# Gate-phase Winograd operand sums: first-row blocks summed on the Pool engine during the last mixer tile, with the Scalar and Vector gate prologues reordered

A Trainium2 kernel in raw Bass, reviewed for correctness before it was run.

## The reference

~~~python
import jax, jax.numpy as jnp
from jax import lax
import numpy as np
D_MODEL = 1024
BATCH = 1
SEQ = 1024
DEPTH = 1
HEAD_DIM = 64
FOX_HEADS = 8
DIL_GROUPS = ((128, 1), (512, 4), (2048, 16))
DIL_HEADS_PER_GROUP = 4
DIL_HEADS = DIL_HEADS_PER_GROUP * len(DIL_GROUPS)
D_FF = 4 * D_MODEL
ROPE_THETA = 500000.0
ROPE_DIM = HEAD_DIM // 4
Q_BLOCK = 128
EPS = 1e-6
NEG_INF = -1e30
FOX_W = FOX_HEADS * HEAD_DIM
DIL_W = DIL_HEADS * HEAD_DIM
DIL_OUT_W = DIL_HEADS_PER_GROUP * HEAD_DIM
IN_SPLIT_SIZES = (FOX_W, FOX_W, FOX_W, FOX_HEADS, DIL_W, DIL_W, DIL_W, D_MODEL, D_MODEL)
D_IN = sum(IN_SPLIT_SIZES)
kernel_name = 'hybrid_fox_dilated_gated_block'
def _rms_norm(x, g):
    xf = x.astype(jnp.float32)
    y = xf * lax.rsqrt(jnp.mean(xf * xf, axis=-1, keepdims=True) + EPS)
    return (y * g.astype(jnp.float32)).astype(x.dtype)
def _partial_rope(x, positions):
    half = ROPE_DIM // 2
    inv_freq = jnp.power(jnp.float32(ROPE_THETA), -jnp.arange(half, dtype=jnp.float32) * 2.0 / ROPE_DIM)
    ang = positions.astype(jnp.float32)[:, None] * inv_freq[None, :]
    cos = jnp.cos(ang)[None, :, None, :]
    sin = jnp.sin(ang)[None, :, None, :]
    xf = x.astype(jnp.float32)
    x1 = xf[..., :half]
    x2 = xf[..., half:ROPE_DIM]
    out = jnp.concatenate([x1 * cos - x2 * sin, x2 * cos + x1 * sin, xf[..., ROPE_DIM:]], axis=-1)
    return out.astype(x.dtype)
def _fox_attention(q, k, v, log_f):
    B, S, H, D = q.shape
    nb = S // Q_BLOCK
    scale = D ** -0.5
    F = jnp.cumsum(log_f, axis=1)
    F_k = jnp.transpose(F, (0, 2, 1))[:, :, None, :]
    k_pos = jnp.arange(S)
    q_blocks = jnp.swapaxes(q.reshape(B, nb, Q_BLOCK, H, D), 0, 1)
    F_blocks = jnp.swapaxes(F.reshape(B, nb, Q_BLOCK, H), 0, 1)
    def one_block(args):
        q_blk, F_blk, i = args
        s = jnp.einsum('bqhd,bkhd->bhqk', q_blk, k, preferred_element_type=jnp.float32) * scale
        s = s + jnp.transpose(F_blk, (0, 2, 1))[..., None] - F_k
        q_pos = i * Q_BLOCK + jnp.arange(Q_BLOCK)
        mask = k_pos[None, :] <= q_pos[:, None]
        s = jnp.where(mask[None, None], s, NEG_INF)
        p = jax.nn.softmax(s, axis=-1)
        return jnp.einsum('bhqk,bkhd->bqhd', p.astype(v.dtype), v)
    out = lax.map(one_block, (q_blocks, F_blocks, jnp.arange(nb)))
    return jnp.swapaxes(out, 0, 1).reshape(B, S, H, D)
def _dilated_group(q, k, v, window, dilation):
    B, S, H, D = q.shape
    L = S // dilation
    W = window // dilation
    blk = W
    Lp = -(-L // blk) * blk
    nb = Lp // blk
    N = B * dilation
    scale = D ** -0.5
    def to_sub(t):
        t = jnp.transpose(t.reshape(B, L, dilation, H, D), (0, 2, 1, 3, 4)).reshape(N, L, H, D)
        t = jnp.pad(t, ((0, 0), (0, Lp - L), (0, 0), (0, 0)))
        return t.reshape(N, nb, blk, H, D)
    def with_prev(t):
        prev = jnp.pad(t[:, :-1], ((0, 0), (1, 0), (0, 0), (0, 0), (0, 0)))
        return jnp.concatenate([prev, t], axis=2)
    qs = to_sub(q)
    k2 = with_prev(to_sub(k))
    v2 = with_prev(to_sub(v))
    s = jnp.einsum('nbqhd,nbkhd->nbhqk', qs, k2, preferred_element_type=jnp.float32) * scale
    a = jnp.arange(blk)
    kk = jnp.arange(2 * blk)
    bidx = jnp.arange(nb)
    diff = blk + a[:, None] - kk[None, :]
    key_idx = bidx[:, None] * blk - blk + kk[None, :]
    mask = ((diff >= 0) & (diff <= W))[None, :, :] & (key_idx >= 0)[:, None, :]
    s = jnp.where(mask[None, :, None], s, NEG_INF)
    m = jnp.max(s, axis=-1, keepdims=True)
    p = jnp.exp(s - m)
    denom = jnp.sum(p, axis=-1, keepdims=True)
    lse = (m + jnp.log(denom))[..., 0]
    out = jnp.einsum('nbhqk,nbkhd->nbqhd', (p / denom).astype(v.dtype), v2)
    out = out.reshape(N, Lp, H, D)[:, :L]
    out = jnp.transpose(out.reshape(B, dilation, L, H, D), (0, 2, 1, 3, 4)).reshape(B, S, H, D)
    lse = jnp.transpose(lse, (0, 1, 3, 2)).reshape(N, Lp, H)[:, :L]
    lse = jnp.transpose(lse.reshape(B, dilation, L, H), (0, 2, 1, 3)).reshape(B, S, H)
    return out, lse
def _dilated_mixture(q, k, v):
    outs, lses = [], []
    for g, (window, dilation) in enumerate(DIL_GROUPS):
        sl = slice(g * DIL_HEADS_PER_GROUP, (g + 1) * DIL_HEADS_PER_GROUP)
        o, lse = _dilated_group(q[:, :, sl], k[:, :, sl], v[:, :, sl], window, dilation)
        outs.append(o)
        lses.append(lse)
    outs = jnp.stack(outs, axis=0)
    alpha = jax.nn.softmax(jnp.stack(lses, axis=0), axis=0)
    return jnp.sum(alpha[..., None].astype(outs.dtype) * outs, axis=0)
def setup_inputs(seed: int = 0) -> dict:
    key = jax.random.key(seed)
    ks = jax.random.split(key, 12)
    f32 = jnp.float32
    def nrm(k, shape, fan_in):
        return jax.random.normal(k, shape, f32) * (fan_in ** -0.5)
    return {
        'x': jax.random.normal(ks[0], (BATCH, SEQ, D_MODEL), f32),
        'norm_attn_g': 1.0 + 0.02 * jax.random.normal(ks[1], (DEPTH, D_MODEL), f32),
        'w_in': nrm(ks[2], (DEPTH, D_MODEL, D_IN), D_MODEL),
        'b_forget': 2.0 + 0.5 * jax.random.normal(ks[3], (DEPTH, FOX_HEADS), f32),
        'w_branch_a': nrm(ks[4], (DEPTH, FOX_W, D_MODEL), FOX_W),
        'w_branch_b': nrm(ks[5], (DEPTH, DIL_OUT_W, D_MODEL), DIL_OUT_W),
        'w_out': nrm(ks[6], (DEPTH, D_MODEL, D_MODEL), D_MODEL),
        'norm_mlp_g': 1.0 + 0.02 * jax.random.normal(ks[7], (DEPTH, D_MODEL), f32),
        'w_up': nrm(ks[8], (DEPTH, D_MODEL, D_FF), D_MODEL),
        'w_down': nrm(ks[9], (DEPTH, D_FF, D_MODEL), D_FF),
        'norm_final_g': 1.0 + 0.02 * jax.random.normal(ks[10], (D_MODEL,), f32),
    }
def reference(x, norm_attn_g, w_in, b_forget, w_branch_a, w_branch_b, w_out,
              norm_mlp_g, w_up, w_down, norm_final_g):
    B, S, _ = x.shape
    positions = jnp.arange(S)
    split_points = [int(v) for v in np.cumsum(IN_SPLIT_SIZES)[:-1]]
    for l in range(DEPTH):
        h = _rms_norm(x, norm_attn_g[l])
        proj = h @ w_in[l]
        qa, ka, va, fa, qb, kb, vb, ga, gb = jnp.split(proj, split_points, axis=-1)
        log_f = jax.nn.log_sigmoid(fa.astype(jnp.float32) + b_forget[l].astype(jnp.float32))
        oa = _fox_attention(qa.reshape(B, S, FOX_HEADS, HEAD_DIM),
                            ka.reshape(B, S, FOX_HEADS, HEAD_DIM),
                            va.reshape(B, S, FOX_HEADS, HEAD_DIM), log_f)
        qb = _partial_rope(qb.reshape(B, S, DIL_HEADS, HEAD_DIM), positions)
        kb = _partial_rope(kb.reshape(B, S, DIL_HEADS, HEAD_DIM), positions)
        ob = _dilated_mixture(qb, kb, vb.reshape(B, S, DIL_HEADS, HEAD_DIM))
        ya = oa.reshape(B, S, FOX_W) @ w_branch_a[l]
        yb = ob.reshape(B, S, DIL_OUT_W) @ w_branch_b[l]
        mixed = jax.nn.sigmoid(ga) * ya + jax.nn.sigmoid(gb) * yb
        x = x + mixed @ w_out[l]
        h = _rms_norm(x, norm_mlp_g[l])
        x = x + jnp.square(jax.nn.relu(h @ w_up[l])) @ w_down[l]
    return _rms_norm(x, norm_final_g)
_drawn_inputs = setup_inputs
def setup_inputs(seed=0):
    import zlib
    import numpy as np
    out = dict(_drawn_inputs(seed))
    spreads = {}
    factors = {'norm_attn_g': 6.822, 'norm_mlp_g': 8.932, 'norm_final_g': 8.483}
    for name, (base, spread) in spreads.items():
        noise = np.random.default_rng([zlib.crc32(name.encode()), seed]).standard_normal(out[name].shape)
        drawn = base * np.exp(spread * noise) if base else spread * noise
        out[name] = __import__('jax').numpy.asarray(drawn.astype(out[name].dtype))
    for name, factor in factors.items():
        out[name] = (out[name] * factor).astype(out[name].dtype)
    return out
~~~

## The kernel before

This version passed the check below.

Parts that the change does not touch are left out, as marked.

~~~python
from contextlib import ExitStack
import concourse.bass as bass
from concourse import mybir
ALU = mybir.AluOpType
ACT = mybir.ActivationFunctionType
BF16 = mybir.dt.bfloat16
F32 = mybir.dt.float32
F32R = mybir.dt.float32r
AX_X = mybir.AxisListType.X
P = 128
D = 1024
S = 1024
KC = D // P
HD = 64
HALF = 512
EPS = 1e-6
BIG = 1e30
FOX_HEADS = 8
FOX_W = FOX_HEADS * HD
DILATIONS = (1, 4, 16)
DIL_W = 4 * HD * len(DILATIONS)
COL_FA = 3 * FOX_W
COL_QB = COL_FA + FOX_HEADS
COL_KB = COL_QB + DIL_W
COL_VB = COL_KB + DIL_W
COL_GA = COL_VB + DIL_W
COL_GB = COL_GA + D
QSCALE = float(HD) ** -0.5
FMAX = 3.0e38
FF_BLOCKS = 8
N_DIL = 2 * len(DILATIONS)
N_FOX = FOX_HEADS // 2
N_GATE = KC
CH0 = 1
CH_BR = CH0 + 3 * (N_DIL + N_FOX) + 4
CH_OUT = CH_BR + N_GATE
STEPS = 16
BLOCKS = STEPS // 2
MIX = N_DIL + N_FOX
UP = 16
OUT_ORDER = (0, 4, 1, 5, 2, 6, 3, 7)
NB = UP + 32
# ... lines 43 to 56 left out
NG = 6
# ... lines 58 to 64 left out
G_PRODUCT = {x: i + 1 for i, x in enumerate(x for n in range(NG + 1) for x in gate_products(n))}
G_FORMS = [(0, 0), (0, 1), (0, 2), (1, 0), (1, 1)]
for _n in range(1, NG):
    G_FORMS += [x for x in ((_n + 1, 0), (_n, 2), (_n + 1, 1)) if x[0] < NG]
G_FORM = {x: i + 1 for i, x in enumerate(G_FORMS)}
def gate_sigmoids(n):
    if n == 0:
        return [(0, "11")]
    if n == NG:
        return [(n - 2, "12"), (n - 1, "22"), (n - 1, "21"), (n - 1, "12")]
    return [x for x in ((n - 1, "22"), (n - 2, "12"), (n - 1, "21"), (n, "11")) if x[0] >= 0]
G_SIG = {x: 4 + i + 1 for i, x in enumerate(x for n in range(NG + 1) for x in gate_sigmoids(n))}
G_SLOT = {"11": (0, 0), "21": (1, 1), "22": (2, 2), "12": (3, 4)}
GATE_STORES = (6, 6, 6, 3, 3, 1, 1, 2)
T_ORDER = ("t2", "t1", "t3", "t4")
T_FORM = {x: i + 1 for i, x in enumerate(T_ORDER)}
T_OPS = 8
N_HALF = 3 * (6 + 4) + 2
def gate_slot(q, what):
    return G_SLOT[what][q % 2]
def form_of(n):
    return n if n < UP else UP + (n - UP) // 2
N_FORM = form_of(NB - 1) + 1
def last_use(u, j):
    return PRODUCT[u if u < UP else 2 * u - UP + 1, j]
PRODUCT = {x: len(G_PRODUCT) + i + 1 for i, x in enumerate(x for n in range(NB + 1) for x in block_products(n))}
A_FORMS = [(0, 0), (0, 1), (0, 2), (1, 0), (1, 1)]
for _n in range(1, UP):
    A_FORMS += [(_n + 1, 0), (_n, 2), (_n + 1, 1)]
A_FORMS += [(UP, 2)] + [(u, b) for u in range(UP + 1, N_FORM) for b in range(3)]
A_FORM = {x: len(G_FORM) + i + 1 for i, x in enumerate(A_FORMS)}
H_FORMS = [(w, k) for k in range(3) for w in ("b11", "b21", "t2")]
H_FORMS += [("b11", 3), ("t13", 0), ("t13", 1), ("t13", 2), ("b21", 3), ("t2", 3), ("t13", 3), ("t4b", 0), ("t4b", 1),
            ("t4b", 2), ("t4b", 3)]
H_FORM = {x: len(T_FORM) + i + 1 for i, x in enumerate(H_FORMS)}
Y_ORDER = (4, 5, 6, 7, 0, 1, 2, 3)
Y_POOL = (2, 5)
D_ORDER = (P1, P6, P2, P5, P7, P4, P3)
D_FORM = {(c, j): 7 * c + i + 1 for c in range(8) for i, j in enumerate(D_ORDER)}
FINAL = [x for n in range(NB - 4, NB + 1) for x in ((n - 1, "22"), (n - 1, "12"), (n - 1, "21"), (n, "11"))
# ... lines 105 to 130 left out
WIDE_ORDER = ((2, 0), (0, 0), (2, 1), (0, 1), (1, 0), (1, 1))
SUM_ORDER = ((0, 0), (0, 1), (1, 0), (1, 1))
WEIGH_STEPS = {(N_DIL, 2): 0, (N_DIL, 3): 1, (N_DIL, 8): 2, (N_DIL, 9): 3, (N_DIL + 1, 5): 4, (N_DIL + 1, 8): 5}
SUM_STEPS = {(N_DIL, 3): 0, (N_DIL, 10): 1, (N_DIL + 1, 6): 2, (N_DIL + 1, 13): 3}
SECOND_BANK = {N_DIL: (N_DIL + 1, 4), N_DIL + 1: (N_DIL + 2, 3), N_DIL + 2: (N_DIL + 3, 2), N_DIL + 3: (N_DIL + 4, 0)}
HI_STEPS = {(N_DIL, 5): 24, (N_DIL, 11): 25, (N_DIL + 1, 2): 26, (N_DIL + 1, 8): 27, (N_DIL + 1, 13): 28,
            (N_DIL + 2, 4): 29, (N_DIL + 2, 10): 30, (N_DIL + 3, 2): 31, (N_DIL + 3, 9): 32}
LO_STEPS = {(N_DIL, 6): (24, 0), (N_DIL, 7): (24, 1), (N_DIL, 13): (25, 0), (N_DIL, 14): (25, 1),
# ... lines 139 to 141 left out
K_HI_STEPS = {N_DIL: (3, 4), N_DIL + 1: (6, 10), N_DIL + 2: (6, 8)}
K_LO_STEPS = {N_DIL: (4, 5), N_DIL + 1: (11, 12), N_DIL + 2: (9, 10)}
ROTATE_OPS = {3: (0,), 4: (1,), 5: (2, 3), 6: (4, 5), 7: (6, 7), 9: (8,), 10: (9,), 11: (10, 11),
# ... lines 145 to 191 left out
def build(nc, x, g_attn, w_in, b_forget, w_branch, w_out, g_mlp, w_up, w_down, g_final, rope, f_rows, r_rows, m_rows, a_rows, x_mid, hidden, sg, out):
# ... lines 193 to 199 left out
    with ExitStack() as ctx:
        def sb(name, shape, dt):
            return ctx.enter_context(nc.sbuf_tensor(name, shape, dt))
        def sem(name):
            return ctx.enter_context(nc.semaphore(name))
# ... lines 205 to 220 left out
        HI_KB = ((184, 192, 200), (154, 158, 162))
        LO_KB = ((188, 196, 206), (144, 180, 148))
        a_hi_t = [[at(f"a_hi{s}_{b}", [P, 2 + b // 2, HALF], F32R, HI_KB[s][b]) for b in range(3)] for s in range(2)]
        a_lo_t = [[at(f"a_lo{s}_{b}", [P, 2 + b // 2, HALF], F32R, LO_KB[s][b]) for b in range(3)] for s in range(2)]
        a_raw_t = [[at(f"a_raw{s}_{b}", [P, 2 + b // 2, HALF], F32, LO_KB[s][b]) for b in range(3)] for s in range(2)]
        spare = [at(f"spare{i}", [P, 3, HALF], F32, 168 + 6 * i) for i in range(2)]
        FORM_KB = (64, 80, 96, 0, 16, 32, 48)
        dn_b = [at(f"dn_b{j}", [P, 2, 2, 2, HALF], F32R, FORM_KB[j]) for j in range(7)]
        dn_raw = [at(f"dn_raw{j}", [P, 2, 2, 2, HALF], F32, FORM_KB[j]) for j in range(7)]
        f_sq = at("f_sq", [P, 4, HALF], F32, FORM_KB[P1])
        f_acc = at("f_acc", [P, 1024], F32, FORM_KB[P6])
        f_g = at("f_g", [P, 1024], F32, FORM_KB[P6] + 4)
        y_tile = [at(f"y{i}", [P, 1024], F32, FORM_KB[(P2, P5, P7, P4)[i // 2]] + 4 * (i % 2))[:] for i in range(8)]
        gt_b = [at(f"gt_b{j}", [P, 2, 4, HALF], F32R, 64 + 16 * j) for j in range(3)]
        gt_raw = [at(f"gt_raw{j}", [P, 2, 4, HALF], F32, 64 + 16 * j) for j in range(3)]
        t1_raw = at("t1_raw", [P, 4, HALF], F32, 128)
        stage4 = at("stage4", [P, 4, HALF], F32, 128)
        stage5 = sb("stage5", [P, HALF], F32)
        inv_last = at("inv_last", [P, 1024], F32, 206)
        gate_old = at("gate_old", [P, 1024], F32, 180)
        raw_b = [at(f"raw_b{i}", [P, 768], F32, 168 + 3 * i) for i in range(2)]
        wsp_b = [at(f"wsp_b{i}", [P, 2, 768], F32R, 184 + 6 * i) for i in range(2)]
        sgl = [at(f"sgl{i}", [P, 2, 1024], F32, 196 + 8 * i) for i in range(2)]
        ident = sb("ident", [P, P], F32)
        ident_b = sb("ident_b", [P, P], BF16)
        diag_b = sb("diag_b", [P, P], BF16)
        dil_bias = sb("dil_bias", [P, 3, P], F32)
        mean_w = sb("mean_w", [P, P], F32)
        st_rows = sb("st_rows", [P, len(DILATIONS) * P], F32)
# ... lines 250 to 261 left out
        PS = [ctx.enter_context(nc.psum_tensor(f"ps{i}", [P, 1024], F32)) for i in range(4)]
# ... lines 263 to 349 left out
        def ga_block(q, what):
            if what in ("a11", "a12"):
                return a_raw_t[q % 2][0][:, ("a11", "a12").index(what), :]
            if what in ("s2", "s1"):
                return a_raw_t[q % 2][1][:, ("s2", "s1").index(what), :]
            return spare[q % 2][:, {"a21": 0, "s3": 0, "a22": 1, "s4": 2}[what], :]
        og = keep[:, 0:6144].rearrange("p (g c) -> p g c", g=3)
        ob = keep[:, 6144:8192]
        def dil_out(g, pair):
            return (og[:, g, :] if g < 2 else ob)[:, pair * 1024:(pair + 1) * 1024]
        kp = keep[:, :].rearrange("p (k c) -> p k c", k=KC)
        gate0 = (tmp[:, 4, :], tmp[:, 2, :])
        def x_tile(i):
            return keep[:, i * 1024:(i + 1) * 1024]
        forget = [x_tile(i)[0:FOX_HEADS] for i in range(4, 8)]
        left, right = slice(0, HALF), slice(HALF, 2 * HALF)
        def ps_bank(i):
            return PS[i // 2][:, (i % 2) * HALF:(i % 2 + 1) * HALF]
        def bank_a(q):
            return ps_bank(q % 2)
        def bank_c(q):
            return ps_bank(2 + q % 4)
        def bank_b(q):
            return ps_bank(6 + q % 2 if q < UP else 6)
        def bank_e(q):
# ... lines 375 to 451 left out
        inv_stored = sem("inv_stored")
        inv_in = sem("inv_in")
        norm_ok = sem("norm_ok")
        stat_t = sem("stat_t")
        stat_out = sem("stat_out")
        stat_stored = sem("stat_stored")
        stat_in = sem("stat_in")
        y_scaled = sem("y_scaled")
        y_pool = sem("y_pool")
        lexp_ok = sem("lexp_ok")
        alpha_f = sem("alpha_f")
        alpha_stored = sem("alpha_stored")
        wide_in = [sem(f"wide_in{i}") for i in range(2)]
        weighted = sem("weighted")
        comb_ok = sem("comb_ok")
        sgl_in = [sem(f"sgl_in{i}") for i in range(2)]
        br_hi = sem("br_hi")
        br_lo = sem("br_lo")
        sig_ok = sem("sig_ok")
        gmul = sem("gmul")
        mixed_ok = sem("mixed_ok")
        m_hi = sem("m_hi")
        m_lo = sem("m_lo")
        xct_done = sem("xct_done")
        xres = sem("xres")
# ... lines 477 to 534 left out
        def _(sp):
            def load_chunk(slot, src, dst=None):
                dst = raw[slot][:, :] if dst is None else dst[:, :]
                n = src.shape[1] * src.shape[2]
                sp.dma_start(dst[:, 0:n].rearrange("p (k c) -> p k c", k=src.shape[1]), src).then_inc(w_in_s[slot], 16)
            def load_bias(f):
                for h in range(2):
                    sp.dma_start(fbias[f % 2][:, h, :],
                                 f_rows[2 * f + h:2 * f + h + 1, :].broadcast_to((P, S))).then_inc(fbias_in[f % 2], 16)
            def spread_inverses(f):
# ... lines 545 to 547 left out
                sp.wait_ge(inv_stored, 16 * (f + 1))
                sp.wait_ge(vt_done, 2 * min(N_DIL + f + 2, MIX))
                for h in range(2):
                    sp.dma_start((inv_wide if f < N_FOX - 1 else inv_last[:, :])[h * HD:(h + 1) * HD, :],
# ... lines 552 to 582 left out
            for c in range(2, CH_BR):
# ... lines 584 to 606 left out
                if c == CH0 + 3 * N_DIL + 9:
                    sp.wait_ge(weighted, 4)
                    load_bias(1)
                    sp.wait_ge(max_done, STEPS * (N_DIL + 1))
                    load_wide(4)
                    load_wide(5)
# ... lines 613 to 615 left out
                if c == CH0 + 3 * MIX:
                    sp.wait_ge(max_done, STEPS * (MIX - 2))
                    load_bias(3)
                sp.wait_ge(w_lo, c - 1)
# ... lines 620 to 660 left out
            def store_t(q):
                sp.wait_ge(t_ok, 4 * q + 1)
                sp.dma_start(hidden[q, P7], t3).then_inc(t3_out, 16)
                sp.wait_ge(t_ok, 4 * q + 2)
                sp.dma_start(hidden[q, P6], t2).then_inc(t2_out, 16)
                sp.wait_ge(t_ok, 4 * q + 3)
                sp.dma_start(hidden[q, P5], u12).then_inc(t1_out, 16)
                sp.wait_ge(t_ok, 4 * q + 4)
                sp.dma_start(hidden[q, P4], t4).then_inc(t4_out, 16)
            def store_u21(q):
                sp.wait_ge(u21_ok, q + 1)
# ... lines 672 to 695 left out
            def load_sig(m):
# ... lines 697 to 705 left out
                sp.dma_start(sgl[m % 2][:, :, :], sg[m].rearrange("a p c -> p a c")).then_inc(sgl_in[m % 2], 16)
            sp.wait_ge(norm_ok, N_FOX - 1)
            sp.wait_ge(vt_done, 2 * MIX)
            load_ga(0, "a11")
            load_ga(0, "a12")
            store_plain(0, gate0[0])
            sp.wait_ge(tr_done, units_before(STEPS * MIX))
            load_ga(0, "a21")
            load_ga(0, "a22")
# ... lines 715 to 860 left out
        def _(pool):
# ... lines 862 to 865 left out
            def settle():
                pool.wait_ge(consts, n[0])
            step(pool.memset(ident[:], 0.0))
            step(pool.memset(ident_b[:], 0.0))
# ... lines 870 to 876 left out
            for m in (ident, ident_b):
                step(pool.affine_select(out=m[:], in_=m[:], compare_op=ALU.not_equal, fill=1.0, base=0,
                                        pattern=[[-1, P]], channel_multiplier=1))
            step(pool.affine_select(out=diag_b[:], in_=diag_b[:], compare_op=ALU.is_ge, fill=BIG,
                                    base=0, pattern=[[-1, P]], channel_multiplier=1))
            step(pool.affine_select(out=dil_bias[:, 0, :], in_=dil_bias[:, 0, :], compare_op=ALU.is_ge, fill=BIG,
                                    base=0, pattern=[[1, P]], channel_multiplier=-1))
            for m in (1, 2):
                step(pool.affine_select(out=dil_bias[:, m, :], in_=dil_bias[:, m, :], compare_op=ALU.is_ge, fill=BIG,
                                        base=0, pattern=[[-1, P]], channel_multiplier=1))
            settle()
            step(pool.affine_select(out=dil_bias[:, 2, 0:64], in_=dil_bias[:, 2, 0:64], compare_op=ALU.is_ge, fill=BIG,
                                    base=63, pattern=[[0, 64]], channel_multiplier=-1))
            pool.wait_ge(table_in, 16 * (len(DILATIONS) + 1))
            for k, n in enumerate(Y_POOL):
                pool.wait_ge(y_scaled, k + 1)
                pool.tensor_tensor(y_tile[Y_ORDER[n]], y_tile[Y_ORDER[n]], f_g[:], ALU.mult).then_inc(y_pool, 1)
        N_CONST = 8 + 2 + 1 + 1 + 2 + 1
        @block.tensor
        def _(pe):
            def products_by_chunk(ps, w, mv, ready, n0):
                for k in range(KC):
                    pe.wait_ge(ready, n0 + k + 1)
                    for half in range(2):
                        cols = slice(half * HALF, (half + 1) * HALF)
                        for n, (wp, mp) in enumerate(((0, 0), (0, 1), (1, 0))):
                            ins = pe.matmul(ps[:, cols], w(wp, k), mv(mp, k)[:, cols], start=(k == 0 and n == 0),
                                            stop=(k == KC - 1 and n == 2), skip_group_check=True)
# ... lines 905 to 926 left out
            def forget_products(half, k):
                cols = slice(half * HALF, (half + 1) * HALF)
                pe.wait_ge(xlo, 8 * half + k + 1)
                for n, (wp, mp) in enumerate(((0, 0), (0, 1), (1, 0))):
                    ins = pe.matmul(PS[2][:, cols], w_of(0)(wp, k), hspl[:, mp, k, cols],
                                    start=(k == 0 and n == 0), stop=(k == KC - 1 and n == 2), skip_group_check=True)
                return ins
            def first_chunks(half):
                if half:
                    pe.wait_ge(xlo, KC)
                for t in range(4):
                    pe.wait_ge(x_scaled, 4 * half + t + 1)
# ... lines 939 to 968 left out
            def scores(G):
# ... lines 970 to 985 left out
                for c0 in range(0, end, 4):
# ... lines 987 to 995 left out
                    for m, (lt, rh, oo) in enumerate(ops):
                        ins = pe.matmul(oo, lt, rh, start=(m == 0), stop=(m == len(ops) - 1), skip_group_check=True)
                ins.then_inc(qk_done, 1)
            def transposes(G):
                pe.wait_ge(exp_done, G + 1)
                if G % STEPS == 3:
                    pe.wait_ge(v_lo, 2 * (G // STEPS) + 2)
                for n, (a, b) in enumerate(units_of(G)):
# ... lines 1004 to 1009 left out
                    ins.then_inc(tr_done, 1)
            def inverse_rows(f):
                pe.wait_ge(inv_done, f + 1)
                pe.wait_ge(on_done, BLOCKS * (N_DIL + f + 1) - (1 if f < N_FOX - 1 else 0))
                pe.transpose(inv_bank, rowinv[:, f * STEPS:(f + 1) * STEPS], ident[:]).then_inc(inv_ok, 1)
            def values(B):
# ... lines 1016 to 1029 left out
            def value_transposes(t, part):
# ... lines 1031 to 1038 left out
                ins.then_inc(vt_done, 1)
            def mixer_steps(first, last, between):
                for G in range(first, last + 2):
                    if G < last:
# ... lines 1043 to 1078 left out
            C = CH0 + 3 * MIX
# ... lines 1080 to 1086 left out
            def first_gate():
                pe.wait_ge(exp_done, STEPS * MIX)
                pe.wait_ge(w_lo, C + 3)
                plain_gate(0, 0, range(3))
            mixer_steps(STEPS * N_DIL, STEPS * MIX, first_gate)
            for n in range(2):
                if n == 1:
                    pe.wait_ge(w_lo, C + 4)
                for half in range(2):
# ... lines 1096 to 1098 left out
                    elif n == 0:
                        inverse_rows(N_FOX - 1)
            pe.wait_ge(pt_lo, units_before(STEPS * MIX))
            def gate_b(j, part, k):
                if j == P1:
# ... lines 1104 to 1111 left out
            def gate_product(q, j):
                b, i = form_place(j)
                pe.wait_ge(a_lo, G_FORM[q, b])
                if j in (P6, P5, P7, P4):
                    pe.wait_ge(hf_lo, T_FORM[{P6: "t2", P5: "t1", P7: "t3", P4: "t4"}[j]])
                if j == P1:
                    pe.wait_ge(sig_ok, 3 if q < 2 else G_SIG[q - 2, "21"])
# ... lines 1119 to 1222 left out
            def product(n, j):
# ... lines 1224 to 1258 left out
                for k in range(ks):
                    if n == 0:
                        pe.wait_ge(hf_lo, H_FORM[{P1: "b11", P2: "b21", P6: "t2", P5: "t13", P7: "t13", P4: "t4b",
                                                  P3: "t4b"}[j], k])
                    for m, (wp, mp) in enumerate(((0, 0), (0, 1), (1, 0))):
# ... lines 1264 to 1295 left out
        def _(act):
# ... lines 1297 to 1393 left out
            def exps(G):
                n = len(tiles_of(G))
                act.wait_ge(max_done, G + 1)
                after(act, tr_done, units_before(G - 1))
                act.activation(probs(G)[:, 0:n * P], psc[G % 2][:, 0:n * P], ACT.Exp,
                               bias=stat(G, 0), scale=-1.0, accum_out=stat(G, 1)).then_inc(exp_done, 1)
            def probs_hi(G):
                for n, (a, b) in enumerate(units_of(G)):
# ... lines 1402 to 1404 left out
                    act.copy(pt_tiles(G, 0, a, b),
                             tr_bank(G, u)[:, 0:(b - a) * P].rearrange("p (j c) -> p j c", c=P)
                             ).then_inc(pt_hi, 1)
            def inverse_rows(f):
                act.wait_ge(inv_ok, f + 1)
                after(act, inv_stored, 16 * f)
# ... lines 1411 to 1416 left out
            def side_work(G):
# ... lines 1418 to 1425 left out
                if s in K_HI_STEPS.get(t, ()):
                    k_stack(t + 1, K_HI_STEPS[t].index(s))
            def mixer_steps(first, last):
                for G in range(first, last + 3):
                    t, s = divmod(G, STEPS)
# ... lines 1431 to 1472 left out
            mixer_steps(STEPS * N_DIL, STEPS * MIX)
            act.wait_ge(pv_done, BLOCKS * MIX)
            act.wait_ge(on_done, BLOCKS * MIX)
            def gate_form_hi(q, b):
                if b == 0:
                    act.wait_ge(a_in[q % 2], 64 * (q // 2 + 1))
                else:
                    act.wait_ge(a_sum, 4 * q + (0, 3, 4)[b])
                if q >= 2:
                    act.wait_ge(done, G_PRODUCT[q - 2, (P2, P5, P3)[b]])
                elif q == 1:
                    act.wait_ge(w_used, CH_BR)
                elif b == 0:
                    act.wait_ge(x_back[5], 16)
                src = spare[q % 2] if b == 2 else a_raw_t[q % 2][b]
                act.copy(a_hi_t[q % 2][b][:], src[:]).then_inc(a_hi, 1)
            def t_hi(what):
                if what == "t1":
                    act.wait_ge(w_used, CH_BR)
                act.wait_ge(h_sum, {"t2": 6, "t1": 4, "t3": 5, "t4": 8}[what])
                if what == "t1":
                    ins = act.copy(hspl[:, 0, 0:4, HALF:2 * HALF], t1_raw[:])
                else:
                    j = ("t2", "t3", "t4").index(what)
                    ins = act.copy(gt_b[j][:, 0, :, :], gt_raw[j][:, 1, :, :])
                ins.then_inc(hf_hi, 1)
            def gate_s1(q):
                act.wait_ge(done, G_PRODUCT[q, P1])
                if q >= 1:
                    act.wait_ge(sig_ok, G_SIG[q - 1, "11"])
                act.copy(bank_11, bank_a(q)).then_inc(s1_ok, 1)
            def place_free(q, what):
# ... lines 1505 to 1507 left out
                elif gate_slot(q, what) < 4:
                    act.wait_ge(hf_lo, T_FORM["t1"])
            def gate_s2(q):
                act.wait_ge(done, G_PRODUCT[q, P6])
# ... lines 1512 to 1530 left out
                act.activation(place, src, ACT.Sigmoid).then_inc(sig_ok, 1)
            def branch_hi(k):
                act.wait_ge(done, G_PRODUCT[NG - 1, (P6, P7, P4)[k // 2]])
                if k < 4:
                    act.wait_ge(norm_ok, k + 1)
                src = keep[:, k * 1024:(k + 1) * 1024] if k < 4 else ob[:, (k - 4) * 1024:(k - 3) * 1024]
                act.copy(br_in[:, 0, k, :], src).then_inc(br_hi, 1)
            C = CH0 + 3 * MIX
            act.wait_ge(raw_out, 6 * MIX + 4)
            split_hi(C + 3)
            for x in gate0:
                act.activation(x, x, ACT.Sigmoid).then_inc(sig_ok, 1)
            gate_form_hi(0, 0)
            inverse_rows(N_FOX - 1)
            gate_form_hi(0, 1)
            act.wait_ge(w_used, C + 3)
            act.wait_ge(q_lo, BLOCKS * MIX)
            act.activation(gate_old[:, :], PS[0][:], ACT.Sigmoid).then_inc(sig_ok, 1)
            gate_form_hi(0, 2)
            t_hi("t2")
            act.wait_ge(w_used, C + 4)
            act.wait_ge(x_back[7], 16)
            act.activation(gate_old[:, :], PS[1][:], ACT.Sigmoid).then_inc(sig_ok, 1)
            t_hi("t1")
            gate_s1(0)
            t_hi("t3")
            gate_form_hi(1, 0)
            gate_sigmoid(0, "11")
            gate_s2(0)
            gate_form_hi(1, 1)
            t_hi("t4")
            for n in range(1, NG):
                more = n + 1 < NG
                gate_s1(n)
                if more:
                    gate_form_hi(n + 1, 0)
                gate_s3(n - 1)
                gate_form_hi(n, 2)
                for q, what in gate_sigmoids(n)[:-2]:
                    gate_sigmoid(q, what)
# ... lines 1571 to 1590 left out
            def mixed_hi(k):
                act.wait_ge(mixed_ok, k + 1)
                act.copy(hspl[:, 0, k, :], kp[:, k, :]).then_inc(m_hi, 1)
            for m in range(N_GATE):
                split_hi(CH_BR + m + 2)
# ... lines 1596 to 1611 left out
            def h_hi(what, k):
# ... lines 1613 to 1618 left out
                elif what == "t2":
                    act.wait_ge(h_sum, T_OPS + 5 * k + 2)
                    ins = act.copy(up_b[2][:, 0, k, :], up_t2[:, 1, k, :])
                else:
                    e = ("t13", "t4b").index(what)
                    act.wait_ge(h_sum, T_OPS + 5 * k + (5, 3)[e])
                    if k < 3 and e == 0:
                        act.wait_ge(o_used, k + 1)
# ... lines 1627 to 1797 left out
        def _(dve):
# ... lines 1799 to 1819 left out
            for half in range(2):
# ... lines 1821 to 1825 left out
                for c in range(KC):
# ... lines 1827 to 1836 left out
                    dve.scalar_tensor_tensor(out=hspl[:, 1, c, cols], in0=bank, scalar=ga_g[:, c:c + 1],
                                             in1=hspl[:, 0, c, cols].bitcast(F32), op0=ALU.mult,
                                             op1=ALU.subtract).then_inc(xlo, 1)
            def rotate(u, which, half, n):
                x = group_half((k_raw, q_raw(u))[which], u, half)
# ... lines 1842 to 1892 left out
            def maxes(G):
                n = len(tiles_of(G))
                dve.wait_ge(qk_done, G + 1)
                if G >= STEPS * N_DIL and G % STEPS == 0:
                    f = G // STEPS - N_DIL
                    dve.wait_ge(fbias_in[f % 2], 32 * (f // 2 + 1))
                sc = psc[G % 2][:, 0:n * P]
                dve.tensor_tensor_reduce(sc, sc, score_bias(G, n), 1.0, FMAX, ALU.add, ALU.min,
                                         stat(G, 0)).then_inc(max_done, 1)
            def probs_lo(G):
                for n, (a, b) in enumerate(units_of(G)):
# ... lines 1904 to 1924 left out
            def sum_group(n):
# ... lines 1926 to 1928 left out
                after(dve, comb_ok, n - 1)
                dve.tensor_tensor(dst, dst, dil_out(g, pair), ALU.add).then_inc(comb_ok, 1)
            def normalise(f):
                dve.wait_ge(inv_in, 32 * (f + 1))
                dve.wait_ge(on_done, BLOCKS * (N_DIL + f + 1))
                o = keep[:, f * 1024:(f + 1) * 1024]
                dve.tensor_tensor(o, o, inv_wide if f < N_FOX - 1 else inv_last[:, :], ALU.mult).then_inc(norm_ok, 1)
            def side_work(G):
                t, s = divmod(G, STEPS)
# ... lines 1938 to 1955 left out
                return jobs
            def mixer_steps(first, last):
                for G in range(first, last + 3):
                    t, s = divmod(G, STEPS)
# ... lines 1960 to 1966 left out
                    if first <= G - 1 < last:
                        probs_lo(G - 1)
                        if first and G > first and s == 0:
                            inverses(t - N_DIL - 1)
                    if G < last and G % 2 == 0 and G // 2 + 1 < BLOCKS * MIX:
                        query_lo(G // 2 + 1)
                    if s in (1, 2) and G < last:
                        values_lo(t, s - 1)
                    for job in jobs[1:]:
                        job()
                    if G < last and (t, s) in WEIGH_STEPS:
                        weigh(WEIGH_STEPS[t, s])
                    if G < last and (t, s) in SUM_STEPS:
                        sum_group(SUM_STEPS[t, s])
            split_lo(3)
            for n in range(4):
                rotate(0, 0, 1, n)
            k_stack(0, 0)
            k_stack(0, 1)
            for n in range(8):
                rotate(0, 1, n // 4, n % 4)
            split_lo(4)
            query_lo(0)
            mixer_steps(0, STEPS * N_DIL)
            split_lo(CH0 + 3 * N_DIL + 4)
            dve.wait_ge(tr_done, units_before(STEPS * N_DIL))
            dve.memset(q_fox[0:64, 1, 1, :].bitcast(F32), 0.0)
# ... lines 1994 to 1999 left out
            ins.then_inc(alpha_f, 1)
            dve.wait_ge(lexp_ok, 1)
            for g in range(3):
                ins = dve.tensor_tensor(by_phase(mix_r[:, g, :], g), by_phase(mix_e[:, g, :], g), group_stat(g, 1), ALU.mult)
            link(ins)
            link(dve.tensor_tensor(top, mix_r[:, 0, :], mix_r[:, 1, :], ALU.add))
            link(dve.tensor_tensor(top, top, mix_r[:, 2, :], ALU.add))
            link(dve.reciprocal(top, top))
            for g in range(3):
                ins = dve.tensor_tensor(alpha[:, g, :], mix_e[:, g, :], top, ALU.mult)
            ins.then_inc(alpha_f, 1)
            split_lo(CH0 + 3 * N_DIL + 5)
            mixer_steps(STEPS * N_DIL, STEPS * MIX)
            def add(out, a, b, op=ALU.add):
                return dve.tensor_tensor(out, a, b, op)
            def gate_sums(q):
                a = {x: ga_block(q, x) for x in ("a11", "a12", "a21", "a22", "s1", "s2", "s3", "s4")}
                dve.wait_ge(a_in[q % 2], 64 * (q // 2 + 1))
                if q == 1:
                    dve.wait_ge(x_back[7], 32)
                elif q >= 2:
                    dve.wait_ge(done, G_PRODUCT[q - 2, P5])
                add(a["s1"], a["a21"], a["a22"]).then_inc(a_sum, 1)
                dve.wait_ge(a_sum, 4 * q + 1)
                add(a["s3"], a["a11"], a["a21"], ALU.subtract).then_inc(a_sum, 1)
                add(a["s2"], a["s1"], a["a11"], ALU.subtract).then_inc(a_sum, 1)
                dve.wait_ge(a_sum, 4 * q + 3)
                add(a["s4"], a["a12"], a["s2"], ALU.subtract).then_inc(a_sum, 1)
            def gate_form_lo(q, b):
                dve.wait_ge(a_hi, G_FORM[q, b])
                dve.wait_ge(a_sum, 4 * q + 4)
                src = spare[q % 2] if b == 2 else a_raw_t[q % 2][b]
                add(a_lo_t[q % 2][b][:], src[:], a_hi_t[q % 2][b][:].bitcast(F32), ALU.subtract).then_inc(a_lo, 1)
            l2, l3, l4 = (x[:, 1, :, :] for x in gt_raw)
            z = t1_raw[:, :, :]
            def h_block(e, half):
                return (hspl[:, part, 4 * e:4 * e + 4, half * HALF:(half + 1) * HALF].bitcast(F32) for part in range(2))
            t_steps = [0]
            def t_step(ins):
                t_steps[0] += 1
                ins.then_inc(h_sum, 1)
                dve.wait_ge(h_sum, t_steps[0])
            def t_lo(what):
                dve.wait_ge(hf_hi, T_FORM[what])
                if what == "t1":
                    ins = add(hspl[:, 1, 0:4, HALF:2 * HALF], z, hspl[:, 0, 0:4, HALF:2 * HALF].bitcast(F32), ALU.subtract)
                else:
                    j = ("t2", "t3", "t4").index(what)
                    ins = add(gt_b[j][:, 1, :, :], gt_raw[j][:, 1, :, :], gt_b[j][:, 0, :, :].bitcast(F32), ALU.subtract)
                ins.then_inc(hf_lo, 1)
            def gate_c22(q):
                dve.wait_ge(done, G_PRODUCT[q, P5])
                dve.wait_ge(s3_ok, q + 1)
                o = gate_stage(q, "22")
                add(o, o, bank_c(q)).then_inc(c22_ok, 1)
            def gate_c12(q):
                dve.wait_ge(done, G_PRODUCT[q, P3])
                dve.wait_ge(s2_ok, q + 1)
                o = gate_stage(q, "12")
                add(o, o, bank_c(q)).then_inc(c12_ok, 1)
            def branch_lo(k):
                dve.wait_ge(br_hi, k + 1)
                src = keep[:, k * 1024:(k + 1) * 1024] if k < 4 else ob[:, (k - 4) * 1024:(k - 3) * 1024]
                add(br_in[:, 1, k, :], src, br_in[:, 0, k, :].bitcast(F32), ALU.subtract).then_inc(br_lo, 1)
            C = CH0 + 3 * MIX
            dve.wait_ge(pv_done, BLOCKS * MIX)
            t_step(add(l3, *h_block(0, 1)))
            t_step(add(z, *h_block(0, 0)))
            t_step(add(l2, *h_block(1, 1)))
            split_lo(C + 3)
            t_step(add(z, l3, z, ALU.subtract))
            t_step(add(l3, l2, l3, ALU.subtract))
            t_step(add(l2, l2, z, ALU.subtract))
            gate_sums(0)
            gate_form_lo(0, 0)
            normalise(N_FOX - 1)
            t_step(add(l4, *h_block(1, 0)))
            t_step(add(l4, l4, l2, ALU.subtract))
            gate_form_lo(0, 1)
            t_lo("t2")
            t_lo("t1")
            gate_form_lo(0, 2)
            gate_sums(1)
            gate_form_lo(1, 0)
            t_lo("t3")
            gate_form_lo(1, 1)
            t_lo("t4")
            for n in range(1, NG):
                more = n + 1 < NG
                if more:
                    gate_sums(n + 1)
                gate_c22(n - 1)
                if more:
                    gate_form_lo(n + 1, 0)
                if n >= 2:
                    gate_c12(n - 2)
# ... lines 2096 to 2110 left out
            def mixed_lo(c):
                dve.wait_ge(m_hi, c + 1)
                dve.tensor_tensor(hspl[:, 1, c, :], kp[:, c, :], hspl[:, 0, c, :].bitcast(F32), ALU.subtract).then_inc(m_lo, 1)
            for m in range(N_GATE):
                g = sgl[m % 2]
# ... lines 2116 to 2162 left out
            def h_t2a(k):
                dve.wait_ge(h_scaled, 2 * k + 2)
                add(up_t2[:, 1, k, :], h_tile(k, 1)[:, right], h_tile(k, 0)[:, right], ALU.subtract).then_inc(h_sum, 1)
            def h_t2b(k):
                dve.wait_ge(h_sum, T_OPS + 5 * k + 1)
                add(up_t2[:, 1, k, :], up_t2[:, 1, k, :], h_tile(k, 0)[:, left]).then_inc(h_sum, 1)
            def h_t4(k):
                dve.wait_ge(hf_lo, H_FORM["b21", k])
                dve.wait_ge(h_sum, T_OPS + 5 * k + 2)
                add(h_tile(k, 1)[:, left], h_tile(k, 1)[:, left], up_t2[:, 1, k, :], ALU.subtract).then_inc(h_sum, 1)
            def h_t1(k):
                dve.wait_ge(hf_lo, H_FORM["b11", k])
                dve.wait_ge(h_sum, T_OPS + 5 * k + 3)
                t = h_tile(k, 0)
                add(t[:, left], t[:, right], t[:, left], ALU.subtract).then_inc(h_sum, 1)
            def h_t3(k):
                dve.wait_ge(h_sum, T_OPS + 5 * k + 4)
                t = h_tile(k, 0)
                add(t[:, right], h_tile(k, 1)[:, right], t[:, right], ALU.subtract).then_inc(h_sum, 1)
            def h_lo(what, k):
                dve.wait_ge(hf_hi, H_FORM[what, k])
# ... lines 2184 to 2187 left out
                elif what == "t2":
                    dve.wait_ge(h_sum, T_OPS + 5 * k + 3)
                    out, src = up_b[2], up_t2[:, 1, k, :]
                if what in ("t13", "t4b"):
# ... lines 2192 to 2450 left out
def kernel(**inputs):
# ... lines 2452 to 2479 left out
    args = [nc.dram_tensor(f"in_{k}", a.shape, mybir.dt.from_np(a.dtype), kind="ExternalInput").ap()
            for k, a in arrays.items()]
    out = nc.dram_tensor("out_y", (S, D), F32, kind="ExternalOutput").ap()
    f_rows = nc.dram_tensor("f_rows", (FOX_HEADS, S), F32, kind="Internal").ap()
    r_rows = nc.dram_tensor("r_rows", (FOX_HEADS, S), F32, kind="Internal").ap()
    x_mid = nc.dram_tensor("x_mid", (KC, P, S), F32, kind="Internal").ap()
    sg = nc.dram_tensor("sg", (KC, 2, P, S), F32, kind="Internal").ap()
    hidden = nc.dram_tensor("hidden", (UP, 7, P, HALF), F32, kind="Internal").ap()
    m_rows = nc.dram_tensor("m_rows", (len(DILATIONS), 8 * S), F32, kind="Internal").ap()
    a_rows = nc.dram_tensor("a_rows", (len(DILATIONS), 32, P), F32, kind="Internal").ap()
# ... lines 2490 to 2493 left out
~~~

## The change

The gate phase needs four operand combinations (`t1` to `t4`) built from the hi/lo halves of the normalised input in `hspl`. The change has the idle Pool engine form the two first-row blocks into `b11_raw` and `b12_raw` while the last attention tile is still running. The Vector engine forms the lower-right block as soon as the last scores are finished, and `T_OPS` falls from 8 to 6. The Scalar and Vector prologues are reordered so that the first gate products can start sooner.

~~~diff
--- before.py
+++ after.py
@@ -77,9 +77,9 @@
 G_SLOT = {"11": (0, 0), "21": (1, 1), "22": (2, 2), "12": (3, 4)}
 GATE_STORES = (6, 6, 6, 3, 3, 1, 1, 2)
 T_ORDER = ("t2", "t1", "t3", "t4")
 T_FORM = {x: i + 1 for i, x in enumerate(T_ORDER)}
-T_OPS = 8
+T_OPS = 6
 N_HALF = 3 * (6 + 4) + 2
 def gate_slot(q, what):
     return G_SLOT[what][q % 2]
 def form_of(n):
@@ -233,8 +233,10 @@
         y_tile = [at(f"y{i}", [P, 1024], F32, FORM_KB[(P2, P5, P7, P4)[i // 2]] + 4 * (i % 2))[:] for i in range(8)]
         gt_b = [at(f"gt_b{j}", [P, 2, 4, HALF], F32R, 64 + 16 * j) for j in range(3)]
         gt_raw = [at(f"gt_raw{j}", [P, 2, 4, HALF], F32, 64 + 16 * j) for j in range(3)]
         t1_raw = at("t1_raw", [P, 4, HALF], F32, 128)
+        b11_raw = at("b11_raw", [P, 4, HALF], F32, 64)
+        b12_raw = at("b12_raw", [P, 4, HALF], F32, 196)
         stage4 = at("stage4", [P, 4, HALF], F32, 128)
         stage5 = sb("stage5", [P, HALF], F32)
         inv_last = at("inv_last", [P, 1024], F32, 206)
         gate_old = at("gate_old", [P, 1024], F32, 180)
@@ -358,8 +360,10 @@
         def dil_out(g, pair):
             return (og[:, g, :] if g < 2 else ob)[:, pair * 1024:(pair + 1) * 1024]
         kp = keep[:, :].rearrange("p (k c) -> p k c", k=KC)
         gate0 = (tmp[:, 4, :], tmp[:, 2, :])
+        def h_block(e, half):
+            return (hspl[:, part, 4 * e:4 * e + 4, half * HALF:(half + 1) * HALF].bitcast(F32) for part in range(2))
         def x_tile(i):
             return keep[:, i * 1024:(i + 1) * 1024]
         forget = [x_tile(i)[0:FOX_HEADS] for i in range(4, 8)]
         left, right = slice(0, HALF), slice(HALF, 2 * HALF)
@@ -460,8 +464,9 @@
         y_pool = sem("y_pool")
         lexp_ok = sem("lexp_ok")
         alpha_f = sem("alpha_f")
         alpha_stored = sem("alpha_stored")
+        upper_ok = sem("upper_ok")
         wide_in = [sem(f"wide_in{i}") for i in range(2)]
         weighted = sem("weighted")
         comb_ok = sem("comb_ok")
         sgl_in = [sem(f"sgl_in{i}") for i in range(2)]
@@ -886,8 +891,15 @@
                                         base=0, pattern=[[-1, P]], channel_multiplier=1))
             settle()
             step(pool.affine_select(out=dil_bias[:, 2, 0:64], in_=dil_bias[:, 2, 0:64], compare_op=ALU.is_ge, fill=BIG,
                                     base=63, pattern=[[0, 64]], channel_multiplier=-1))
+            pool.wait_ge(xlo, 2 * KC)
+            pool.wait_ge(qk_done, STEPS * (MIX - 1))
+            pool.wait_ge(max_done, STEPS * (MIX - 1))
+            for half, dst in enumerate((b11_raw, b12_raw)):
+                for k in range(4):
+                    hi, lo = (x[:, k, :] for x in h_block(0, half))
+                    pool.tensor_tensor(dst[:, k, :], hi, lo, ALU.add).then_inc(upper_ok, 1)
             pool.wait_ge(table_in, 16 * (len(DILATIONS) + 1))
             for k, n in enumerate(Y_POOL):
                 pool.wait_ge(y_scaled, k + 1)
                 pool.tensor_tensor(y_tile[Y_ORDER[n]], y_tile[Y_ORDER[n]], f_g[:], ALU.mult).then_inc(y_pool, 1)
@@ -1488,9 +1500,9 @@
                 act.copy(a_hi_t[q % 2][b][:], src[:]).then_inc(a_hi, 1)
             def t_hi(what):
                 if what == "t1":
                     act.wait_ge(w_used, CH_BR)
-                act.wait_ge(h_sum, {"t2": 6, "t1": 4, "t3": 5, "t4": 8}[what])
+                act.wait_ge(h_sum, {"t2": 4, "t1": 2, "t3": 3, "t4": 6}[what])
                 if what == "t1":
                     ins = act.copy(hspl[:, 0, 0:4, HALF:2 * HALF], t1_raw[:])
                 else:
                     j = ("t2", "t3", "t4").index(what)
@@ -1539,21 +1551,21 @@
             act.wait_ge(raw_out, 6 * MIX + 4)
             split_hi(C + 3)
             for x in gate0:
                 act.activation(x, x, ACT.Sigmoid).then_inc(sig_ok, 1)
+            inverse_rows(N_FOX - 1)
+            t_hi("t2")
             gate_form_hi(0, 0)
-            inverse_rows(N_FOX - 1)
-            gate_form_hi(0, 1)
             act.wait_ge(w_used, C + 3)
             act.wait_ge(q_lo, BLOCKS * MIX)
             act.activation(gate_old[:, :], PS[0][:], ACT.Sigmoid).then_inc(sig_ok, 1)
+            gate_form_hi(0, 1)
             gate_form_hi(0, 2)
-            t_hi("t2")
             act.wait_ge(w_used, C + 4)
             act.wait_ge(x_back[7], 16)
             act.activation(gate_old[:, :], PS[1][:], ACT.Sigmoid).then_inc(sig_ok, 1)
+            gate_s1(0)
             t_hi("t1")
-            gate_s1(0)
             t_hi("t3")
             gate_form_hi(1, 0)
             gate_sigmoid(0, "11")
             gate_s2(0)
@@ -1977,8 +1989,10 @@
                     if G < last and (t, s) in WEIGH_STEPS:
                         weigh(WEIGH_STEPS[t, s])
                     if G < last and (t, s) in SUM_STEPS:
                         sum_group(SUM_STEPS[t, s])
+                    if G == STEPS * MIX:
+                        right_block()
             split_lo(3)
             for n in range(4):
                 rotate(0, 0, 1, n)
             k_stack(0, 0)
@@ -2008,9 +2022,8 @@
             for g in range(3):
                 ins = dve.tensor_tensor(alpha[:, g, :], mix_e[:, g, :], top, ALU.mult)
             ins.then_inc(alpha_f, 1)
             split_lo(CH0 + 3 * N_DIL + 5)
-            mixer_steps(STEPS * N_DIL, STEPS * MIX)
             def add(out, a, b, op=ALU.add):
                 return dve.tensor_tensor(out, a, b, op)
             def gate_sums(q):
                 a = {x: ga_block(q, x) for x in ("a11", "a12", "a21", "a22", "s1", "s2", "s3", "s4")}
@@ -2031,10 +2044,11 @@
                 src = spare[q % 2] if b == 2 else a_raw_t[q % 2][b]
                 add(a_lo_t[q % 2][b][:], src[:], a_hi_t[q % 2][b][:].bitcast(F32), ALU.subtract).then_inc(a_lo, 1)
             l2, l3, l4 = (x[:, 1, :, :] for x in gt_raw)
             z = t1_raw[:, :, :]
-            def h_block(e, half):
-                return (hspl[:, part, 4 * e:4 * e + 4, half * HALF:(half + 1) * HALF].bitcast(F32) for part in range(2))
+            def right_block():
+                dve.wait_ge(qk_done, STEPS * MIX)
+                t_step(add(l2, *h_block(1, 1)))
             t_steps = [0]
             def t_step(ins):
                 t_steps[0] += 1
                 ins.then_inc(h_sum, 1)
@@ -2060,27 +2074,26 @@
             def branch_lo(k):
                 dve.wait_ge(br_hi, k + 1)
                 src = keep[:, k * 1024:(k + 1) * 1024] if k < 4 else ob[:, (k - 4) * 1024:(k - 3) * 1024]
                 add(br_in[:, 1, k, :], src, br_in[:, 0, k, :].bitcast(F32), ALU.subtract).then_inc(br_lo, 1)
+            mixer_steps(STEPS * N_DIL, STEPS * MIX)
             C = CH0 + 3 * MIX
             dve.wait_ge(pv_done, BLOCKS * MIX)
-            t_step(add(l3, *h_block(0, 1)))
-            t_step(add(z, *h_block(0, 0)))
-            t_step(add(l2, *h_block(1, 1)))
+            dve.wait_ge(upper_ok, 8)
+            t_step(add(z, b12_raw[:, :, :], b11_raw[:, :, :], ALU.subtract))
             split_lo(C + 3)
-            t_step(add(z, l3, z, ALU.subtract))
-            t_step(add(l3, l2, l3, ALU.subtract))
+            t_step(add(l3, l2, b12_raw[:, :, :], ALU.subtract))
             t_step(add(l2, l2, z, ALU.subtract))
+            t_step(add(l4, *h_block(1, 0)))
             gate_sums(0)
+            t_step(add(l4, l4, l2, ALU.subtract))
             gate_form_lo(0, 0)
-            normalise(N_FOX - 1)
-            t_step(add(l4, *h_block(1, 0)))
-            t_step(add(l4, l4, l2, ALU.subtract))
             gate_form_lo(0, 1)
             t_lo("t2")
-            t_lo("t1")
+            normalise(N_FOX - 1)
             gate_form_lo(0, 2)
             gate_sums(1)
+            t_lo("t1")
             gate_form_lo(1, 0)
             t_lo("t3")
             gate_form_lo(1, 1)
             t_lo("t4")
~~~

## The check

The check is the build for the chip, then a run in the instruction-level simulator with its race detector on. The run must end, and the outputs must be finite and agree with the reference within bounds. The ways it can end:

A. it passes
B. a data race: two accesses to the same memory (SBUF, PSUM or DRAM) that nothing orders, a PSUM bank conflict among them
C. a semaphore race: a wait that different increments can meet, or an increment or clear that is not ordered with a wait and can change what the wait sees
D. deadlock or hang: instructions wait on each other for ever, whether the build finds the cycle, the simulator stops, or the run times out
E. NaN or inf turns up in an output or on the way
F. wrong values: finite, but they differ from the reference by more than the check allows
G. a read of memory that was never written or still holds another tile's data, or an access out of bounds
H. the build refuses the kernel: no space, an operand or instruction that the hardware rules do not allow, or a check of the builder such as low-precision accumulation
I. the chip stops the program with an error

## The review, before the run

**`h_sum` counts.** The new steps are:
- 1: `l2 = B22`, in `right_block`
- 2: `z = b12 - b11`
- 3: `l3 = l2 - b12`
- 4: `l2 -= z`
- 5: `l4 = B21`
- 6: `l4 -= l2`

The total is 6, which equals `T_OPS`. The Scalar waits `{"t2": 4, "t1": 2, "t3": 3, "t4": 6}` each name the step that finishes that operand. Step 3 reads `l2` before step 4 overwrites it. `t_lo("t2")`, which rewrites `l2` in place, comes after step 6 has read it. The algebra and signs match the old code.

**`upper_ok`.** Pool makes 2 x 4 increments and Vector waits for 8. Together the eight instructions fill both [P, 4, 512] tiles. `h_block(0, 0)` goes to `b11_raw` and `h_block(0, 1)` to `b12_raw`, so no element is left unwritten.

**Pool reading `hspl`.** `xlo >= 2 * KC` covers all 16 lo writes, and each lo write read its hi part. The next writer of that area is `t_hi("t1")`. It waits for `h_sum >= 2`, which follows `upper_ok >= 8`, and for `w_used >= CH_BR`.

**`b12_raw`, 196–204 KB.** Its address and 8 KB size match `sgl[0]`, and the `max_done` wait suggests it is `fbias[0]`. Fox tile f=2 uses `fbias[0]` and its maxes end at 16·9 = 144, which is Pool's wait. The last tile uses `fbias[1]`.
- `gate_sums(0)` then writes `s1`/`s2` at 196–200, after step 3 on the same engine.
- `gate_form_hi(0, 2)` writes 200–206 only after `a_sum >= 4`, which is also after step 3.
- `inv_last` at 206–210 is disjoint.

**`b11_raw`, 64–72 KB, and `l2`, 72–80 KB.** The waits fit a key stack double-buffered by tile parity. Tile 8's half is free at `qk_done` 144 and tile 9's at 160. `K_HI_STEPS` ends at tile 8 preparing tile 9, so the even half is not refilled. `t_hi("t2")` overwrites 64–72 after `h_sum >= 4`, past the only read of `b11_raw` in step 2.

This is the least trusted place, because the mixer allocations are not shown. Any other live tile in these 24 KB would be a race, since the old code touched them only after `pv_done`.

**`inv_last`.** `normalise(N_FOX - 1)` moved later but still precedes `gate_form_lo(0, 2)`, which writes 206–212. `branch_hi` waits on `norm_ok`.

**Deadlock.**
- Scalar's `t_hi("t2")` needs step 4, which needs `split_lo(C + 3)`. The matching `split_hi` was issued earlier on Scalar.
- `inverse_rows` needs the PE transpose and `inv_stored >= 48`, from the stores of the earlier inverses.
- `gate_s1(0)` now precedes `t_hi("t1")`. It needs P1 of q=0, which needs `a_lo >= 1` and `sig_ok >= 3`, both earlier. In `gate_product` only P6, P5, P7 and P4 wait for `hf_lo`, so P1 does not need t1.
- `t_lo("t1")` now follows `gate_sums(1)`, which needs loads and `x_back[7] >= 32`. The second `gate_old` sigmoid precedes `t_hi("t1")`, so there is no cycle unless a hidden load waits on P5.
- Pool's new waits do not feed the mixer. Its constants are already issued, and `y_pool` is needed much later.

**Order of forms.** `a_hi`, `a_lo`, `hf_hi` and `hf_lo` still increment in `G_FORM`/`T_FORM` order.

**Python scope.** `right_block`, `t_step`, `add` and `l2` are all defined before the moved `mixer_steps` call. The first call stops at G = 98, so `G == STEPS * MIX` (160) fires once. At that point `qk_done` 160 has already been required by `maxes(159)`.

**Hardware rules.** Pool touches only SBUF. The Trainium skill's PSUM page bars GpSimd from PSUM, and no PSUM operand appears here. The fp32 Pool add has the same form as the existing `y_tile` multiply. The change adds one more semaphore.

**Numerics.** The fp32 sums and differences are the same as before, so rounding should not change.

Chances: A 82%, B 8%, C 1%, D 4%, E 0.5%, F 2%, G 1%, H 1%, I 0.5%.

Forecast: A

## The result

The version failed with a data race.

~~~text
RaceCondition: Single-core race (core 0)
WRITE(a_lo0_2_78) without proper synchronization with prior op READ(inv_last_125) which is DVE instruction #952, but this WRITE is only synchronized with DVE instructions through #948.
Prior Instruction I-15920 : DVE TensorTensor wait:S[on_done]>=80 out=[dt.float32@keep_51_set+3072:[[8192, 128], [1, 1024]]] in=[dt.float32@keep_51_set+3072:[[8192, 128], [1, 1024]], dt.float32@inv_last_125_set:[[1024, 128], [1, 1024]]] op=AluOpType.mult  update:S[norm_ok]++1
Current Instruction I-15923 : DVE TensorTensor wait:S[a_sum]>=4 out=[dt.float32r@a_lo0_2_78_set:[[1536, 128], [1, 1536]]] in=[dt.float32@spare0_88_set:[[1536, 128], [1, 1536]], dt.float32@a_hi0_2_72_set:[[1536, 128], [1, 1536]]] op=AluOpType.subtract  update:S[a_lo]++1
~~~

## The repair

A later version passed the same check. Against the failing version:

~~~diff
--- before.py
+++ after.py
@@ -2084,18 +2084,19 @@
             t_step(add(l3, l2, b12_raw[:, :, :], ALU.subtract))
             t_step(add(l2, l2, z, ALU.subtract))
             t_step(add(l4, *h_block(1, 0)))
             gate_sums(0)
             t_step(add(l4, l4, l2, ALU.subtract))
             gate_form_lo(0, 0)
             gate_form_lo(0, 1)
             t_lo("t2")
             normalise(N_FOX - 1)
+            dve.wait_ge(norm_ok, N_FOX)
             gate_form_lo(0, 2)
             gate_sums(1)
             t_lo("t1")
             gate_form_lo(1, 0)
             t_lo("t3")
             gate_form_lo(1, 1)
             t_lo("t4")
             for n in range(1, NG):
                 more = n + 1 < NG
~~~

## Why

**The two instructions.** The tool's pair is the multiply in `normalise(N_FOX - 1)` and the subtract in `gate_form_lo(0, 2)`. The first carries `wait:S[on_done]>=80`, which is `BLOCKS * (N_DIL + f + 1)` = 8 * (6 + 3 + 1) for f = 3. It reads `inv_last` and increments `norm_ok`. The second writes `a_lo0_2`, that is `a_lo_t[0][2]`.

**The shared bytes.** `inv_last` is placed at 206 with [P, 1024] fp32, so it covers 206–210 KB. `LO_KB[0][2]` is also 206, and that tile is [P, 3, HALF], so it covers 206–212 KB. The write covers all of `inv_last`. It is a write after a read, with both instructions on the Vector engine.

**What ordered them before.** In the old code two `t_step` calls followed `normalise(N_FOX - 1)`: `add(l4, *h_block(1, 0))` and `add(l4, l4, l2, ALU.subtract)`. `t_step` ends with `dve.wait_ge(h_sum, t_steps[0])`. So Vector waited for instructions issued after the multiply, and only then reached `gate_form_lo(0, 2)`. Those waits covered the multiply as well, although neither names it.

**What the change did.** It moved both `l4` steps ahead of `normalise` and moved `normalise` behind `t_lo("t2")`. After the multiply, the next Vector work is `gate_form_lo(0, 2)`. Its waits are:
- `a_sum >= 4`, met by the last sum of `gate_sums(0)`, which is earlier than the multiply.
- `a_hi >= 3`, met by Scalar's `gate_form_hi(0, 2)`. That waits for `a_sum >= 4`. Earlier, Scalar passed `t_hi("t2")`, whose own wait is only `h_sum >= 4`.

Neither depends on this multiply's increment of `norm_ok` or on any later Vector instruction.

**The tool's numbers.** The latest of its own instructions that Vector has waited for by then is the sixth `t_step`, `add(l4, l4, l2, ALU.subtract)`. After it come `gate_form_lo(0, 0)`, `gate_form_lo(0, 1)`, `t_lo("t2")` and then `normalise`. If only these arithmetic instructions are numbered, the multiply is four after that step. That fits "#952" against "only synchronized with DVE instructions through #948". The numbering rule itself is not shown.

**The repair.** It is one line, `dve.wait_ge(norm_ok, N_FOX)`, between the two calls. `normalise` increments `norm_ok` once for each f, four times in all, and `N_FOX` is 4. The wait therefore passes only when the last `normalise` has completed, its reads included. This supplies the missing order, so it is a cure under the synchronisation model and not a way round the check.

**What has nothing to do with it.** The Pool sums into `b11_raw` and `b12_raw`, `right_block`, `upper_ok`, the new `T_OPS`, the Scalar reordering and the later `t_lo("t1")` are all kept unchanged by the repaired version, which passed. Under this check they are not at fault.

**Not settled.** Moving `normalise` back ahead of a `t_step` should restore the order too; not run.

## On a chip

Nothing shown settles whether a chip would be harmed. The Trainium skill's VectorE page reports stale data for same-engine reads after writes with no semaphore, but gives no measurement of a write after a read like this one. If the subtract's writes did overtake the multiply's reads, the last pair of fox heads would be scaled by wrong inverses in the elements affected.

## The review in hindsight

The step that failed is: "`normalise(N_FOX - 1)` moved later but still precedes `gate_form_lo(0, 2)`, which writes 206–212." The overlap was found and the right two calls were paired. The review then took program order on one engine as sufficient and closed the suspicion without asking which wait covers the multiply.

The code showed otherwise. Dependent Vector steps carry waits on the engine's own semaphores: `t_step` waits on `h_sum` after each instruction, and `gate_sums` has `dve.wait_ge(a_sum, 4 * q + 1)` between its sums. Listing the waits between the two calls in the new order gives only `a_hi` and `a_sum`, both satisfied without the multiply. In the old order two `t_step` calls stood there.

The neighbouring claim, that `gate_sums(0)` writes 196–200 "after step 3 on the same engine", rests on the same reasoning. It holds because step 3 is itself a `t_step` with a wait. Least trust went to the `b11_raw` addresses, where the check found nothing.

## What to carry to other kernels

When instructions of one engine are reordered, list the semaphore waits that used to fall between each pair sharing bytes, and see whether any still covers the earlier one. A wait that belongs to unrelated work may have been the only thing ordering them. Program order on the Vector engine did not satisfy the race detector here, even for a write after a read, and tiles under different names at one address must be compared by byte range.
